# A change to a kernel

A Trainium2 kernel in raw Bass. Each change is traced through the code before it is run; then its result is given, and at the end why.

## The inputs

From the reference program:

~~~python
D_MODEL = 1024
BATCH = 1
SEQ = 1024
DEPTH = 2
DEC_BATCH = 8
DEC_SEQ = 1
PAST_LEN = 256
PAGE_SIZE = 128
N_EVEN = (DEPTH + 1) // 2
N_ODD = DEPTH // 2
MIX_WIDTH = D_MODEL
A_WIDTH = MIX_WIDTH // 2
A_GROUPS = 4
A_GROUP_DIM = A_WIDTH // A_GROUPS
A_CHUNK = 128
B_HEADS = 4
B_HEAD_DIM = (MIX_WIDTH // 2) // B_HEADS
B_WIDTH = B_HEADS * B_HEAD_DIM
B_CONV = 4
B_CHUNK = 64
C_HEADS = 8
C_HEAD_DIM = MIX_WIDTH // (2 * C_HEADS)
C_VDIM = 2 * C_HEAD_DIM
C_QBLOCK = 128
D_FF = ((8 * D_MODEL // 3 + 127) // 128) * 128
FFN_CONV = 3
EPS = 1e-6
EVEN_IN = 2 * A_WIDTH + 4 * B_WIDTH + 2 * B_HEADS
EVEN_SPLITS = [A_WIDTH, 2 * A_WIDTH, 2 * A_WIDTH + 3 * B_WIDTH, 2 * A_WIDTH + 4 * B_WIDTH, 2 * A_WIDTH + 4 * B_WIDTH + B_HEADS]
ODD_IN = 3 * MIX_WIDTH
kernel_name = "hybrid_gmlp_gdn_diffattn_step"
~~~

The reference program's inputs, by name, type and shape:

~~~text
x_prompt: float32 [1, 1024, 1024]
x_sample: float32 [8, 1, 1024]
cache_k: float32 [1, 20, 128, 8, 2, 64]
cache_v: float32 [1, 20, 128, 8, 128]
page_table: int32 [8, 2]
state_gdn: float32 [1, 8, 4, 128, 128]
state_gdn_conv: float32 [1, 8, 3, 1536]
state_ffn_conv: float32 [2, 8, 2, 2816]
norm_mix_pre: float32 [2, 1024]
norm_mix_post: float32 [2, 1024]
norm_ffn_pre: float32 [2, 1024]
norm_ffn_post: float32 [2, 1024]
w_in_even: float32 [1, 1024, 3080]
a_v_norm: float32 [1, 512]
a_w_s: float32 [1, 4, 128, 128]
a_b_s: float32 [1, 4, 128]
b_conv_w: float32 [1, 4, 1536]
b_a_log: float32 [1, 4]
b_dt_bias: float32 [1, 4]
b_out_norm: float32 [1, 128]
w_out_even: float32 [1, 1024, 1024]
w_in_odd: float32 [1, 1024, 3072]
c_lambda: float32 [1, 4, 64]
c_subln: float32 [1, 128]
w_out_odd: float32 [1, 1024, 1024]
w_ffn_gate: float32 [2, 1024, 2816]
w_ffn_up: float32 [2, 1024, 2816]
w_ffn_conv: float32 [2, 3, 2816]
b_ffn_conv: float32 [2, 2816]
w_ffn_down: float32 [2, 2816, 1024]
~~~

## The kernel

This version passes the check below. Parts that the changes do not touch are left out, as marked.

~~~python
import math
from contextlib import ExitStack
import numpy as np
import concourse.bass as bass
from concourse import mybir
ALU = mybir.AluOpType
ACT = mybir.ActivationFunctionType
F32 = mybir.dt.float32
F32R = mybir.dt.float32r
I32 = mybir.dt.int32
AX_X = mybir.AxisListType.X
P = 128
D = 1024
KD = D // P
PROMPT = 1024
SAMPLES = 8
TOK = PROMPT + SAMPLES
CH = TOK // 3
NCHUNK = PROMPT // P
# ... lines 20 to 22 left out
HEADS_B = 4
# ... lines 24 to 29 left out
C_ID, C_INCL, C_STRICT, C_ONE = 0, 128, 256, 384
# ... lines 31 to 72 left out
        first = C_HEAD + HEAD_COLS * h
        c[:, first], c[:, first + 1], c[:, first + 2] = slopes[h], -slopes[h], 64.0 ** -0.5 / slopes[h]
    return c
class Steps:
    def __init__(self, eng, sem, base=0):
        self.eng, self.sem, self.base, self.n = eng, sem, base, 0
# ... lines 79 to 100 left out
def ones_times(pe, T, r, src, first=True, last=True):
    for c in range(3):
        ins = pe.matmul(T.ps[:, 3 * r + c, 0:CH], T.con[:, C_ONE:C_ONE + P], src[:, c * CH:(c + 1) * CH],
                        start=first, stop=last)
    return ins
def rsqrt_of(act, steps, out, sums, scale, eps_col):
    steps.done(act.activation(out, sums, ACT.Ln, scale=scale, bias=eps_col))
    return act.activation(out, out, ACT.Exp, scale=-0.5)
ROOT_TABLES = "natural_log_exp_and_others"
class TileSquares:
    def __init__(self, sem, T, bufs):
        self.T, self.bufs = T, bufs
        self.squared, self.summed = [sem("squared0"), sem("squared1")], [sem("summed0"), sem("summed1")]
    def scalar(self, act, m, n, r):
        act.wait_ge(self.summed[r], n)
        act.activation(self.bufs[r], one(self.T.acc, m), ACT.Square).then_inc(self.squared[r], 1)
# ... lines 117 to 120 left out
class WeightFeed:
    SLOTS = 4
    def __init__(self, nc, T, name, matrices, column, buf, half):
        sem = lambda n: nc.alloc_semaphore(name + n)
# ... lines 125 to 130 left out
        self.column, self.buf, self.half = column, buf, half
# ... lines 132 to 139 left out
    def hi_half(self, act, j, i):
        act.wait_ge(self.landed[self.buf(j)], 16 * i + 16)
        act.wait_ge(self.made[j], i)
        act.activation(self.slot_h[j], self.source(j), ACT.Copy).then_inc(self.hi[j], 1)
    def lo_half(self, pool, j, i):
        pool.wait_ge(self.hi[j], i + 1)
        pool.tensor_tensor(self.slot_l[j], self.source(j), self.slot_h[j], ALU.subtract).then_inc(self.lo[j], 1)
# ... lines 147 to 181 left out
def stage_project(nc, T, name, source, feed, m_tiles, out_scratch=None, tail=None, conv=None, summed=True):
# ... lines 183 to 185 left out
    PAD = 3
    with ExitStack() as ctx:
        sb = lambda n, s, d=F32: ctx.enter_context(nc.sbuf_tensor(name + n, s, d))
        sem = lambda n: nc.alloc_semaphore(name + n)
# ... lines 190 to 203 left out
        if conv is not None:
# ... lines 205 to 210 left out
            conved, silued, kept = sem("conved"), sem("silued"), sem("kept")
# ... lines 212 to 219 left out
        with nc.Block() as block:
            @block.sync
            def _(sp):
                def store(j, i, convolved, acted):
                    if out_scratch is not None:
                        if convolved:
                            sp.wait_ge(silued, BODY * (i - c0) + j + 1)
                            src = cv[:, j % 2, :]
                        elif acted is not None:
                            sp.wait_ge(activated[j], acted)
                            src = out[:, j % 2, PAD:]
                        else:
                            sp.wait_ge(moved[j], i + 1)
                            src = out[:, j % 2, PAD:]
# ... lines 234 to 264 left out
            def _(pool):
# ... lines 266 to 291 left out
                if tail is not None:
                    pool.wait_ge(hi[0], n_iter + 1)
                    pool.tensor_tensor(slot_l[0], traw, slot_h[0], ALU.subtract).then_inc(lo[0], 1)
            @block.scalar
            def _(act):
# ... lines 297 to 303 left out
                def iteration(i, convolved, after):
                    for j in range(BODY):
# ... lines 306 to 308 left out
                        if convolved:
                            act.wait_ge(conved, BODY * (i - 1 - c0) + j + 1)
                            act.activation(cv[:, j % 2, :], cv[:, j % 2, :], ACT.Silu).then_inc(silued, 1)
# ... lines 312 to 321 left out
                for j in range(BODY):
                    if conv is not None:
                        activate(j, n_iter - 1, conv.AFTER)
                    if tail is not None and j == 0:
                        act.wait_ge(t_in, 32)
                        act.wait_ge(made[0], n_iter)
                        act.activation(slot_h[0], traw, ACT.Copy).then_inc(hi[0], 1)
# ... lines 329 to 413 left out
def stage_out_ffn(nc, T, name, layer, out_feed, x_scratch, rows_of_gain, feed, w_down, w_conv, b_conv, state, out_prompt,
# ... lines 415 to 418 left out
    with ExitStack() as ctx:
        sb = lambda n, s, d=F32: ctx.enter_context(nc.sbuf_tensor(name + n, s, d))
        sem = lambda n: nc.alloc_semaphore(name + n)
# ... lines 422 to 443 left out
        cut = lambda t, k, c: t[:, k, CH * c:CH * c + CH]
# ... lines 445 to 447 left out
        sq = [third(gate[:, 2:2 + TOK], n) for n in range(2)]
# ... lines 449 to 464 left out
        was_scaled, n_hi, n_lo, x_out, act_own = sem("was_scaled"), sem("n_hi"), sem("n_lo"), sem("x_out"), sem("act_own")
# ... lines 466 to 490 left out
        with nc.Block() as block:
            @block.sync
            def _(sp):
# ... lines 494 to 528 left out
                for cols, dst in rows:
                    for first, src in ((0, state[layer].rearrange("b j c -> (b j) c")), (2 * SAMPLES, w_conv),
                                       (2 * SAMPLES + 3, b_conv)):
                        sp.dma_start(dst[first:first + src.shape[0], :], src[:, cols]).then_inc(rows_in, 16)
# ... lines 533 to 555 left out
                for cols, src in rows:
                    sp.dma_start(out_prompt[layer, 0][:, cols], src[0:2, :]).then_inc(out_done, 16)
                    sp.dma_start(out_sample[layer, :, 1, cols], src[2:KEEP, :]).then_inc(out_done, 16)
# ... lines 559 to 594 left out
            def _(act):
                steps = Steps(act, act_own)
                def input_hi(k, c):
                    act.activation(cut(T.hh, k, c), cut(T.acc, k, c), ACT.Copy).then_inc(o_hi, 1)
                def weight_hi(m):
                    act.wait_ge(w_in[m % 4], 16 * (m // 4) + 16)
                    act.activation(w_h[m], w_raw[m % 4], ACT.Copy).then_inc(w_hi, 1)
                def square(c, m):
                    n = KD * c + m
                    if c:
                        act.wait_ge(unit_made, n + 1)
                        act.activation(cut(T.acc, m, c), unit(c, m), ACT.Copy).then_inc(moved, 1)
# ... lines 607 to 615 left out
                    act.activation(dst, cut(T.acc, m, c), ACT.Square).then_inc(squared, 1)
# ... lines 617 to 621 left out
                def square_x(c, k):
# ... lines 623 to 638 left out
                    act.activation(dst, cut(T.acc, k, c), ACT.Square).then_inc(x_squared, 1)
# ... lines 640 to 644 left out
                def next_hi(c, k):
                    act.wait_ge(was_scaled, KD * c + k + 1)
                    act.activation(cut(T.hh, k, c), scaled[k % 2], ACT.Copy).then_inc(n_hi, 1)
                def split(s, g):
                    feed.hi_half(act, s, g)
# ... lines 650 to 652 left out
                def first_gate(c):
# ... lines 654 to 658 left out
                    act.activation(gate[:, 2 + CH * c:2 + CH * c + CH], T.ps[:, c, 0:CH], ACT.Copy).then_inc(
                        first_in if c < 2 else gate_in, 1)
                def tile(t, g):
# ... lines 662 to 664 left out
                    act.activation(chunks(gate[:, 2:2 + TOK]), region(T.ps, 0), ACT.Copy).then_inc(gate_in, 1)
# ... lines 666 to 670 left out
                def split_down(g):
                    act.wait_ge(in_d, 16 * g + 16)
                    act.wait_ge(made_d, KD * g)
                    act.activation(down_h, raw_d, ACT.Copy).then_inc(hi_d, 1)
# ... lines 675 to 697 left out
                def end_square(n):
# ... lines 699 to 708 left out
                    act.activation(dst, cut(T.acc, m, c), ACT.Square).then_inc(squared, 1)
# ... lines 710 to 714 left out
                def end_square_x(c, k):
# ... lines 716 to 727 left out
                    act.activation(dst, cut(T.acc, k, c), ACT.Square).then_inc(x_squared, 1)
# ... lines 729 to 733 left out
                def end_hi(c, k):
                    act.wait_ge(was_scaled, NX + KD * c + k + 1)
                    act.activation(cut(T.hh, k, c), scaled[k % 2], ACT.Copy).then_inc(n_hi, 1)
                def query_hi(m):
# ... lines 738 to 742 left out
                    act.activation(q_h[m], queries.raw[m % 4], ACT.Copy).then_inc(q_hi, 1)
                def move_query(q):
# ... lines 745 to 748 left out
                    act.activation(cut(T.acc, m, c), end_bank(NX + q), ACT.Copy).then_inc(q_moved, 1)
# ... lines 750 to 798 left out
                act.wait_ge(n_lo, NX)
# ... lines 800 to 811 left out
                for b in keep_order:
                    act.activation(end_kept(b), flat[:, 512 * b:min(512 * b + 512, FF)], ACT.Copy).then_inc(keep_moved, 1)
# ... lines 814 to 854 left out
                if closing is not None:
# ... lines 856 to 861 left out
                    for t in (0, 1, 2, 3, 4, 5, 7):
# ... lines 863 to 865 left out
                        act.activation(y[t % 4], y_set(t), ACT.Copy).then_inc(y_moved, 1)
            @block.gpsimd
            def _(pool):
                def split(s, g):
                    feed.lo_half(pool, s, g)
# ... lines 871 to 874 left out
                def group(g, more):
# ... lines 876 to 880 left out
                    pool.tensor_tensor(down_l, raw_d, down_h, ALU.subtract).then_inc(lo_d, 1)
# ... lines 882 to 885 left out
                    elif queries is not None:
                        for m in range(2):
                            pool.wait_ge(q_hi, m + 1)
                            pool.tensor_tensor(q_l[m], queries.raw[m], q_h[m], ALU.subtract).then_inc(q_lo, 1)
# ... lines 890 to 893 left out
            def _(pe):
                def ones(dst, src, first=True, last=True):
# ... lines 896 to 911 left out
                def post_sum(c):
# ... lines 913 to 915 left out
                    ones(post, sum1[c % 2]).then_inc(post_made, 1)
                def second_sum(c):
# ... lines 918 to 920 left out
                    ones(second, sum2).then_inc(second_made, 1)
                def last_sum(k):
# ... lines 923 to 925 left out
                    ones(second, last_sq[k % 4], k == 0, k == KD - 1).then_inc(second_made, 1)
                def first_unit(s, c):
                    pe.wait_ge(lo[s], 1)
                    for k in range(KD):
                        pe.wait_ge(n_lo, KD * c + k + 1)
# ... lines 931 to 970 left out
                def end_sum(c):
# ... lines 972 to 974 left out
                    ones(end_post[c], sum1[c]).then_inc(post_made, 1)
                def end_last(m):
# ... lines 977 to 979 left out
                    ones(end_post[2], end_sq[(2 * KD + m) % 4], m == 0, m == KD - 1).then_inc(post_made, 1)
                def end_first_x(k):
                    pe.wait_ge(x_squared, NX + k + 1)
                    ones(second, x_first[k % 2], k == 0, k == KD - 1).then_inc(second_made, 1)
                def end_sum_x(c):
                    pe.wait_ge(rooted2, 3 + c)
                    pe.wait_ge(x_added, X_ADDS + 7 * c)
                    ones(second, x_sum[c]).then_inc(second_made, 1)
                def query(q):
# ... lines 989 to 997 left out
                    for k in range(KD):
                        if m == 0:
                            pe.wait_ge(n_lo, NX + KD * c + k + 1)
# ... lines 1001 to 1101 left out
            def _(dve):
                def input_lo(k, c):
                    dve.wait_ge(o_hi, (k + 1) if c == 0 else KD + 2 * k + c)
                    dve.tensor_tensor(cut(T.hl, k, c), cut(T.acc, k, c), cut(T.hh, k, c), ALU.subtract).then_inc(o_lo, 1)
                def move(c, m):
# ... lines 1107 to 1110 left out
                    dve.tensor_copy(cut(T.acc, m, c), unit(c, m)).then_inc(moved, 1)
                def add(c, m):
# ... lines 1113 to 1115 left out
                    dve.tensor_tensor(sum1[c % 2], sum1[c % 2], sq[m % 2], ALU.add).then_inc(added, 1)
# ... lines 1117 to 1131 left out
                def scale(c, k):
# ... lines 1133 to 1135 left out
                    if n >= 2:
                        dve.wait_ge(n_lo, n - 1)
# ... lines 1138 to 1140 left out
                def next_lo(c, k):
                    dve.wait_ge(n_hi, KD * c + k + 1)
                    dve.tensor_tensor(cut(T.hl, k, c), scaled[k % 2], cut(T.hh, k, c), ALU.subtract).then_inc(n_lo, 1)
# ... lines 1144 to 1162 left out
                def split(steps, t, g):
                    dve.wait_ge(multiplied, 2 * g + t + 1)
                    steps.done(dve.tensor_copy(ah[:, t, :], conv[:]))
                    dve.tensor_tensor(al[:, t, :], conv[:], ah[:, t, :], ALU.subtract).then_inc(a_ready, 1)
                    dve.wait_ge(a_ready, 2 * g + t + 1)
# ... lines 1168 to 1190 left out
                def weight_lo(m):
                    dve.wait_ge(w_hi, m + 1)
                    dve.tensor_tensor(w_l[m], w_raw[m % 4], w_h[m], ALU.subtract).then_inc(w_lo, 1)
# ... lines 1194 to 1221 left out
                def end_scale(c, k):
# ... lines 1223 to 1226 left out
                    if n >= 2:
                        dve.wait_ge(n_lo, NX + n - 1)
                    dve.scalar_tensor_tensor(out=scaled[k % 2], in0=cut(T.acc, k, c), scalar=T.gain[:, k, 1:2], in1=sum2,
                                             op0=ALU.mult, op1=ALU.mult).then_inc(was_scaled, 1)
                def end_lo(c, k):
                    dve.wait_ge(n_hi, NX + KD * c + k + 1)
                    dve.tensor_tensor(cut(T.hl, k, c), scaled[k % 2], cut(T.hh, k, c), ALU.subtract).then_inc(n_lo, 1)
# ... lines 1234 to 1239 left out
                def query_lo(m):
                    dve.wait_ge(q_hi, m + 1)
                    dve.tensor_tensor(q_l[m], queries.raw[m % 4], q_h[m], ALU.subtract).then_inc(q_lo2, 1)
# ... lines 1243 to 1296 left out
                dve.wait_ge(n_lo, NX)
# ... lines 1298 to 1341 left out
                    dve.wait_ge(y_turned, 9)
                    dve.tensor_copy(ys, T.ps[0:SAMPLES, 6:8, :].rearrange("p b n -> p (b n)")).then_inc(y_moved2, 1)
def open_trunk(nc, ctx):
# ... lines 1345 to 1351 stand in the diff
    T.gain = sb("gain", [P, KD, 8])
    T.acc = sb("acc", [P, KD, TOK])
    T.sqsum = sb("sqsum", [P, TOK])
    return T
class split_weights:
    def __init__(self, nc, T, name, columns):
        self.ctx, self.nc, self.T, self.name, self.columns = ExitStack(), nc, T, name, columns
    def __enter__(self):
        self.T.wh = self.ctx.enter_context(self.nc.sbuf_tensor(self.name + "wh", [P, self.columns], F32R))
# ... lines 1361 to 1371 stand in the diff
    return made
HOLDERS = []
class split_pair:
    def __init__(self, nc, T, name):
        self.ctx, self.nc, self.T, self.name = ExitStack(), nc, T, name
    def __enter__(self):
        self.T.pair_base = self.nc.sbuf_base
        self.T.hh = self.ctx.enter_context(self.nc.sbuf_tensor(self.name + "hi", [P, KD, TOK], F32R))
        self.T.hl = self.ctx.enter_context(self.nc.sbuf_tensor(self.name + "lo", [P, KD, TOK], F32R))
    def __exit__(self, *exc):
        return self.ctx.__exit__(*exc)
def over(ap, n):
    return ap.unsqueeze(1).to_broadcast([ap.shape[0], n, ap.shape[-1]])
def per_column(ap, w):
    return ap.unsqueeze(2).to_broadcast([ap.shape[0], ap.shape[1], w])
class TileFeed:
    SLOTS = 2
    def __init__(self, nc, T, name, w, tiles, column):
        sem = lambda n: nc.alloc_semaphore(name + n)
# ... lines 1391 to 1393 left out
    def slots(self, nc, ctx, name):
        self.slot_h, self.slot_l = ([ctx.enter_context(nc.sbuf_tensor(f"{name}{n}{b}", [P, KD, P], F32R))[:]
# ... lines 1396 to 1400 left out
    def hi_half(self, act, n, loads):
        act.wait_ge(self.landed[n % 2], 16 * loads)
        act.activation(self.slot_h[n % 2], self.raw[n % 2], ACT.Copy).then_inc(self.hi, 1)
    def lo_half(self, pool, n):
        pool.wait_ge(self.hi, n + 1)
        pool.tensor_tensor(self.slot_l[n % 2], self.raw[n % 2], self.slot_h[n % 2], ALU.subtract).then_inc(self.lo, 1)
E_V, E_U, E_CONV, E_GATES, E_Z, E_TILES = 0, 4, 8, 20, 21, 25
def even_column(n):
    first = ((E_V, 4), (E_U, 0), (E_CONV, 8), (E_GATES, 24), (E_Z, 20))
    start, tile = [f for f in first if f[0] <= n][-1]
    return P * (tile + n - start)
class TokenRows:
    def __init__(self, nc, ctx, T, qkv, pre, gain_rows, x_prompt, x_sample, gains):
        sem = lambda n: nc.alloc_semaphore("tr_" + n)
        self.T, self.x_prompt, self.x_sample, self.gains = T, x_prompt[0], x_sample.rearrange("b s d -> (b s) d"), gains
        lent = qkv[:].rearrange("p m n -> p (m n)")
# ... lines 1417 to 1421 left out
        self.halves = [T.acc[:, 0:4, :], qkv[:, 0:4, :]]
        self.sums = ctx.enter_context(nc.sbuf_tensor("tr_sums", [P, 2, NCHUNK + 1], F32))
        self.ident_in, self.rest_in, self.broadcast, self.small_in = (
            sem(n) for n in "ident_in rest_in broadcast small_in".split())
# ... lines 1426 to 1441 left out
    def sync_small(self, sp):
        sp.dma_start(self.raw[NCHUNK], self.x_sample).then_inc(self.small_in, 16)
        for n, g in enumerate(self.gains):
            sp.dma_start(self.gain_in[2 * n:2 * n + 2, :], g).then_inc(self.small_in, 16)
    def scalar_root(self, act, t):
        n, steps = self.rows(t), Steps(act, self.own, 2 * t)
        total, root = self.sums[0:n, 0, t:t + 1], self.sums[0:n, 1, t:t + 1]
        self.landed(act, t)
        steps.done(act.activation(self.T.sqsum[0:n, 0:D], self.raw[t], ACT.Square, accum_out=total))
        steps.done(act.activation(root, total, ACT.Ln, scale=1.0 / D, bias=self.T.eps[0:n, :]))
        act.activation(root, root, ACT.Exp, scale=-0.5).then_inc(self.rooted, 1)
    def vector_norm(self, dve, t):
# ... lines 1454 to 1459 left out
        dve.scalar_tensor_tensor(out=self.normed[t], in0=self.raw[t], scalar=self.sums[0:n, 1, t:t + 1],
                                 in1=self.gain_rows[0:n, :], op0=ALU.mult, op1=ALU.mult).then_inc(self.norm_done, 1)
    def tensor_raw(self, pe, t):
        self.landed(pe, t)
        for half in range(2):
            if t > 0:
                pe.wait_ge(self.raw_moved[half], t)
            if t == NCHUNK:
                for k in range(KD):
                    src = (self.raw[t], self.gain_in)[half]
                    ins = pe.transpose(self.T.ps[:, 6 + half, 8 * k:8 * k + 8], src[:, P * k:P * k + P], self.T.ident[0:8, 0:8])
            else:
                for k in range(4):
                    ins = pe.transpose(self.T.ps[:, 6 + half, P * k:P * k + P],
                                       self.raw[t][:, P * (4 * half + k):P * (4 * half + k) + P], self.T.ident)
            ins.then_inc(self.raw_turned, 1)
    def tensor_normed(self, pe, t):
        pe.wait_ge(self.norm_done, t + 1)
        n = self.rows(t)
        for half in range(2 if t < NCHUNK else 1):
            if t > 0:
                pe.wait_ge(self.lo, 2 * t - 1 + half)
            for k in range(4 if t < NCHUNK else KD):
                ins = pe.transpose(self.T.ps[:, 4 + half, n * k:n * k + n],
                                   self.normed[t][:, P * (4 * half + k):P * (4 * half + k) + P], self.T.ident[0:n, 0:n])
            ins.then_inc(self.turned, 1)
    def split_view(self, t, half):
        if t == NCHUNK:
            return self.T.ps[:, 4, 0:8 * KD].rearrange("p (k n) -> p k n", n=SAMPLES), slice(0, KD)
        return self.T.ps[:, 4 + half, :].rearrange("p (k n) -> p k n", n=P), slice(4 * half, 4 * half + 4)
    def scalar_split(self, act, t):
        for half in range(2 if t < NCHUNK else 1):
            src, k = self.split_view(t, half)
            act.wait_ge(self.turned, 2 * t + half + 1)
            act.activation(self.T.hh[:, k, self.columns(t)], src, ACT.Copy).then_inc(self.hi, 1)
    def vector_split(self, dve, t):
        for half in range(2 if t < NCHUNK else 1):
            src, k = self.split_view(t, half)
            dve.wait_ge(self.hi, 2 * t + half + 1)
            dve.tensor_tensor(self.T.hl[:, k, self.columns(t)], src, self.T.hh[:, k, self.columns(t)], ALU.subtract
                              ).then_inc(self.lo, 1)
    def vector_raw(self, dve, t):
# ... lines 1502 to 1504 left out
        else:
            for part in range(2):
                src = self.T.ps[:, 6, 32 * part:32 * part + 32].rearrange("p (k n) -> p k n", n=SAMPLES)
                ins = dve.tensor_copy(self.halves[part][:, :, self.columns(t)], src)
        ins.then_inc(self.raw_moved[0], 1)
    def scalar_raw(self, act, t):
        act.wait_ge(self.raw_turned, 2 * t + 2)
        if t < NCHUNK:
            out, src = self.halves[1][:, :, self.columns(t)], self.T.ps[:, 7, :].rearrange("p (k n) -> p k n", n=P)
        else:
            out, src = self.T.gain[:], self.T.ps[:, 7, 0:64].rearrange("p (k n) -> p k n", n=8)
        act.activation(out, src, ACT.Copy).then_inc(self.raw_moved[1], 1)
    def store(self, sp, x_scratch):
        xs = x_scratch.rearrange("(k p) n -> k p n", p=P)
        for half in range(2):
            sp.wait_ge(self.raw_moved[half], NCHUNK + 1)
# ... lines 1521 to 1524 left out
def stage_even(nc, T, tokens, x_scratch, feed, qkv, gates, w_conv, conv_state, conv_prompt, conv_sample, v_gain, w_s, b_s, chunk_v,
               a_log, dt_bias, consts, ready):
    G, M, TAPS, PAD = 4, 3 * HEADS_B, 4, 3
    ROWS, KEEP = 3 * SAMPLES + 4, 3 + SAMPLES
    last_step = E_TILES
    with ExitStack() as ctx:
# ... lines 1531 to 1536 stand in the diff
        rest = 2048 + 3 * TOK
        prm = T.wraw[:, rest:rest + M * ROWS].rearrange("p (t r) -> p t r", r=ROWS)
        last = T.wraw[:, rest + M * ROWS:rest + M * (ROWS + KEEP)].rearrange("p (t r) -> p t r", r=KEEP)
# ... lines 1540 to 1542 left out
        used = [G * TOK]
        lent = qkv[:].rearrange("p m n -> p (m n)")
        def borrow(width):
            first = used[0]
# ... lines 1547 to 1553 stand in the diff
        w00, gain, sm = borrow(G), borrow(G), four(borrow(G * SAMPLES))
        cv, incl = T.sqsum[0:SAMPLES, 0:G * P], T.con[:, C_INCL:C_INCL + P]
        u, v = T.acc[:, 0:G, :], T.acc[:, G:2 * G, :]
        hr = slice(32, 32 + HEADS_B)
# ... lines 1558 to 1563 stand in the diff
        v_squared, v_summed, v_logged, v_rooted, v_normed = (
            sem(n) for n in "v_squared v_summed v_logged v_rooted v_normed".split())
        turned, vt_moved, mixed_made, mix_moved, mix_own = (
            sem(n) for n in "turned vt_moved mixed_made mix_moved mix_own".split())
        cv_turned, cv_moved, cv_out = sem("cv_turned"), sem("cv_moved"), sem("cv_out")
        n_squared, n_summed, n_logged, n_rooted, n_scaled = (
            sem(n) for n in "n_squared n_summed n_logged n_rooted n_scaled".split())
# ... lines 1571 to 1577 left out
        cut = lambda ap, c: ap[:, c * CH:(c + 1) * CH]
        loads = lambda n: n // 2 + 1 + (n % 2 == 0 and n >= E_GATES)
        sums = T.ps[:, 4:7, 0:CH]
# ... lines 1581 to 1586 left out
        with nc.Block() as block:
            @block.sync
            def _(sp):
# ... lines 1590 to 1600 left out
                sp.dma_start(T.con[:, P:512], consts[:, P:512]).then_inc(x.rest_in, 16)
# ... lines 1602 to 1640 left out
            def _(pe):
# ... lines 1642 to 1644 left out
                def times(n, c, k, first, final):
                    for m, (w, h) in enumerate(((feed.slot_h, T.hh), (feed.slot_h, T.hl), (feed.slot_l, T.hh))):
                        ins = pe.matmul(bank(n, c), w[n % 2][:, k, :], cut(h[:, k, :], c),
                                        start=first and m == 0, stop=final and m == 2)
# ... lines 1649 to 1688 left out
                def tile(n):
                    pe.wait_ge(feed.lo, n + 1)
                    for c in range(3):
                        free(n, c)
# ... lines 1693 to 1701 stand in the diff
                        pe.wait_ge(vt_moved, c - 1)
                    for g in range(G):
                        ins = pe.transpose(T.ps[:, 6 + c % 2, P * g:P * g + P], v[:, g, P * c:P * c + P], T.ident)
# ... lines 1705 to 1714 left out
                for n in range(1, E_TILES):
                    if n > 1:
                        tile(n)
                    if n == 1:
                        for half in range(2):
                            pe.wait_ge(x.raw_moved[half], NCHUNK + 1)
                        pe.wait_ge(rows_in, 32)
                        for t in range(M):
                            ins = pe.transpose(T.ps[:, 7, ROWS * t:ROWS * t + ROWS], small_rows[:, P * t:P * t + P],
# ... lines 1724 to 1733 stand in the diff
                        for g in range(G):
                            ins = pe.transpose(T.ps[:, 7, P * g:P * g + P], wn[:, g, :], T.ident)
                        ins.then_inc(w_turned, 1)
# ... lines 1737 to 1746 left out
                            mix(c)
                    for c in (2 * (n - 8), 2 * (n - 8) + 1):
                        if 0 <= c < NCHUNK:
# ... lines 1750 to 1761 stand in the diff
                        for t in range(M):
                            ins = pe.transpose(kept_flat[:, P * t:P * t + P], last[:, t, :], T.ident)
                        ins.then_inc(k_turned, 1)
            @block.scalar
            def _(act):
                def take_unit(n, c):
# ... lines 1768 to 1770 left out
                    act.activation(cut(T.acc[:, row, :], c), bank(n, c), function).then_inc(act_took, 1)
# ... lines 1772 to 1796 left out
                for s in range(1, last_step + 1):
# ... lines 1798 to 1813 left out
                    if convolved(s - 2):
                        m = s - 2 - E_CONV
                        act.wait_ge(conved, m + 1)
                        act.activation(qkv[:, m, :], qkv[:, m, :], ACT.Silu).then_inc(silued, 1)
# ... lines 1818 to 1826 stand in the diff
                        act.wait_ge(v_logged, 1)
                        act.activation(v_rstd, v_rstd, ACT.Exp, scale=-0.5).then_inc(v_rooted, 1)
                    for c in (2 * (s - 9), 2 * (s - 9) + 1):
                        if 0 <= c < NCHUNK:
                            act.wait_ge(turned, c + 1)
# ... lines 1832 to 1837 stand in the diff
                        if m >= 2:
                            act.wait_ge(n_scaled, m - 1)
# ... lines 1840 to 1851 stand in the diff
                        act.activation(gates[0:HEADS_B, :], gates[0:HEADS_B, :], ACT.Sigmoid)
                        act.wait_ge(g1, 1)
                        steps.done(act.activation(t1[hr, :], t1[hr, :], ACT.Exp, scale=-1.0))
                        steps.note(act.activation(t1[hr, :], t1[hr, :], ACT.Ln, bias=T.one[hr, :]))
# ... lines 1856 to 1858 left out
            def _(dve):
                def move(n):
                    t = n - E_CONV
                    for c in range(3):
# ... lines 1863 to 1865 left out
                        if n == E_GATES:
                            dve.tensor_copy(cut(gates[:], c), T.ps[0:64, (3 * n + c) % 4, 0:CH]).then_inc(dve_took, 1)
                        else:
                            dve.tensor_copy(pre[:, n % 2, PAD + c * CH:PAD + (c + 1) * CH], bank(n, c)).then_inc(dve_took, 1)
                def convolve(steps, n):
# ... lines 1871 to 1873 left out
                    src, cv_p, cv_s = pre[:, n % 2, :], qkv[:, m, 0:PROMPT], qkv[:, m, PROMPT:TOK]
                    dve.wait_ge(dve_took, 3 * m + 3)
                    steps.note(dve.tensor_scalar(cv_p, src[:, 0:PROMPT], tap[0], None, ALU.mult))
                    steps.done(dve.tensor_scalar(cv_s, st[0], tap[0], None, ALU.mult))
                    for j in range(1, TAPS - 1):
                        steps.note(dve.scalar_tensor_tensor(out=cv_p, in0=src[:, j:j + PROMPT], scalar=tap[j], in1=cv_p,
# ... lines 1880 to 1882 left out
                    dve.scalar_tensor_tensor(out=qkv[:, m, :], in0=src[:, PAD:], scalar=tap[TAPS - 1], in1=qkv[:, m, :],
# ... lines 1884 to 1906 left out
                split(2)
                for t in range(3, NCHUNK):
                    norm(t + 1)
# ... lines 1910 to 1915 stand in the diff
                        dve.wait_ge(rows_turned, 1)
                        dve.tensor_copy(prm, T.ps[:, 7, 0:M * ROWS].rearrange("p (t r) -> p t r", r=ROWS)).then_inc(prm_done, 1)
                        dve.memset(pre[:, :, 0:PAD], 0.0)
                    if s == 4:
                        dve.wait_ge(x.rest_in, 16)
                        dve.wait_ge(w_turned, 1)
                        dve.tensor_tensor(wt, four(T.ps[:, 7, :]), over(incl, G), ALU.mult).then_inc(w_masked, 1)
                    if s == 7:
                        dve.wait_ge(v_rooted, 1)
                        for g in range(G):
                            dve.scalar_tensor_tensor(out=v[:, g, :], in0=v[:, g, :], scalar=gain[:, g:g + 1], in1=v_rstd,
# ... lines 1927 to 1946 left out
                    if 15 <= s <= 22:
# ... lines 1948 to 1950 left out
                        dve.scalar_tensor_tensor(out=qkv[:, m, :], in0=qkv[:, m, :], scalar=factor, in1=rstd[m % 2],
# ... lines 1952 to 1971 left out
            def _(pool):
                for n in range(2):
                    feed.lo_half(pool, n)
                for s in range(1, last_step + 1):
# ... lines 1976 to 1979 left out
                            pool.wait_ge(feed.lo, s + 2)
                            pool.memset(feed.raw[0], 0.0).then_inc(t_zero, 1)
                    if convolved(s - 1):
# ... lines 1983 to 1988 stand in the diff
        self.block = T.sqsum[:, 512:512 + (LEVELS + 1) * BLOCK + 8]
        self.masks = self.block[:, 0:LEVELS * BLOCK].rearrange("p (l n) -> p l n", l=LEVELS)
        self.ident = self.block[:, LEVELS * BLOCK:(LEVELS + 1) * BLOCK]
        self.own = self.block[:, (LEVELS + 1) * BLOCK:]
        self.sel = T.wraw[0:64, 5632:6144].rearrange("p (h n) -> p h n", h=HEADS_B)
    def load(self, sp):
        sp.dma_start(self.block, self.consts[:, C_BLOCK:C_END]).then_inc(self.landed, 16)
        for half in range(2):
            sp.dma_start(self.sel[32 * half:32 * half + 32],
                         self.consts[32 * half:32 * half + 32, C_SEL + 512 * half:C_SEL + 512 * half + 512]
                         .rearrange("p (h n) -> p h n", h=HEADS_B)).then_inc(self.landed, 16)
def stage_delta(nc, T, qkv, gates, ready, state_out, state_in, sample_out, g_out, first_weights):
# ... lines 2001 to 2004 left out
    with ExitStack() as ctx:
        sb = lambda n, s, d=F32: ctx.enter_context(nc.sbuf_tensor("gd_" + n, s, d))
        sem = lambda n: nc.alloc_semaphore("gd_" + n)
# ... lines 2008 to 2039 left out
        Q = lambda c, h: qkv[:, h, cols(c)]
        K = lambda c, h: qkv[:, H + h, cols(c)]
        V = lambda c, h: qkv[:, 2 * H + h, cols(c)]
# ... lines 2043 to 2055 left out
        with nc.Block() as block:
            @block.tensor
            def _(pe):
                def spread_gates(c):
# ... lines 2060 to 2067 left out
                    for h in heads:
                        for half in range(2):
                            r = slice(32 * half, 32 * half + 32)
                            pe.matmul(bank[1 - half][:, h, :], sel[r, h, :], gates[r, cols(c)],
# ... lines 2072 to 2309 left out
            def _(dve):
# ... lines 2311 to 2332 left out
                def first(c):
                    dve.wait_ge(masked, c + 1)
                    dve.tensor_tensor(ttc[:, c % 3], over(ident[:], H), am[:, c % 2, 0], ALU.subtract).then_inc(first_tt, 1)
# ... lines 2336 to 2338 left out
                def update(c, l):
# ... lines 2340 to 2344 left out
                    dve.tensor_tensor(tc[:, c % 3], tc[:, c % 3], small[5], ALU.subtract).then_inc(updated, 1)
# ... lines 2346 to 2479 left out
            def _(act):
# ... lines 2481 to 2497 left out
                def take_keys(c):
# ... lines 2499 to 2501 left out
                    act.activation(kbe[:, c % 3], bank[3], ACT.Copy).then_inc(k_taken, 1)
                def take_values(c):
                    act.wait_ge(v_turned, c + 1)
                    act.activation(qkv[:, 2 * H:3 * H, cols(c)], bank[2], ACT.Copy).then_inc(v_taken, 1)
                def move_p1(c, l):
                    act.wait_ge(p1_made, (SMALL - 1) * c + l)
                    act.activation(p1[:], small[4], ACT.Copy).then_inc(p1_moved, 1)
# ... lines 2509 to 2513 left out
                def move_p6(c):
                    act.wait_ge(p6_made, c + 1)
                    act.activation(p6[rows(2, 2)], wide[rows(2, 2)], ACT.Copy).then_inc(p6_moved, 1)
                def move_w2(c):
                    act.wait_ge(w2_made, c + 1)
                    act.activation(w2[:, c % 2], bank[7], ACT.Copy, scale=-1.0).then_inc(w2_moved, 1)
# ... lines 2520 to 2536 left out
                def sample_rows(b):
                    act.wait_ge(kq_s_made, 2 * b + 2)
                    act.activation(kq_rows[:, 4 * b:4 * b + 4, :], bank[6 + b], ACT.Copy).then_inc(kq_s_moved, 1)
                def sample_take():
                    act.wait_ge(s_turned, 1)
                    act.activation(ktut[:], T.ps[:, 0, 0:2 * P], ACT.Copy).then_inc(s_taken, 1)
# ... lines 2543 to 2635 left out
def mixer_even(nc, T, x_t, tokens, ins, outs, consts, first_weights):
    with ExitStack() as ctx:
        qkv = ctx.enter_context(nc.sbuf_tensor("qkv", [P, 3 * HEADS_B, TOK], F32))
# ... lines 2639 to 2699 left out
def stage_heads(nc, T, weights, samples, consts, nlam, subln_cols, subln_rows, c_lambda, c_subln, page_table, k_out, v_out,
# ... lines 2701 to 2720 left out
    with ExitStack() as ctx:
        sb = lambda n, s, d=F32: ctx.enter_context(nc.sbuf_tensor("at_" + n, s, d))
        sem = lambda n: nc.alloc_semaphore("at_" + n)
# ... lines 2724 to 2790 left out
        with nc.Block() as block:
# ... lines 2792 to 2853 left out
            def _(pe):
# ... lines 2855 to 2873 left out
                def turn_kv(g, n):
# ... lines 2875 to 2879 left out
                    src = kv[n // 2]
# ... lines 2881 to 2993 left out
                def sample_output():
# ... lines 2995 to 2999 left out
                    pe.matmul(T.ps[:, 1, 0:J], T.con[:, C_ONE:C_ONE + P], ssq, start=True, stop=True).then_inc(ss_made, 1)
# ... lines 3001 to 3019 left out
            def _(act):
                def hi_weights(b, g):
                    act.wait_ge(w_landed[b], 16 * g + 16)
                    act.wait_ge(unit_made, UNITS * (g - 1) + 3 * b + 3)
                    act.activation(slot_h[b][:], raw[b], ACT.Copy).then_inc(w_hi[b], 1)
                def move_v(g, c):
# ... lines 3026 to 3028 left out
                    act.activation(vin[:, c * CH:(c + 1) * CH], unit_bank, ACT.Copy).then_inc(v_moved, 1)
                def take_columns(h, p):
                    act.activation(cur[:, p, :], table[:, bass.ds(h * HEAD_COLS, HEAD_COLS)], ACT.Copy).then_inc(cur_done, 1)
                def split_hi(h, p, n):
                    cols = slice(HALF * n, HALF * n + HALF)
                    act.activation(kh[:, cols], kin[:, cols], ACT.Copy).then_inc(hi_done, 1)
# ... lines 3035 to 3040 left out
                def take_kv(g, n):
                    act.wait_ge(kv_turned, 4 * g + n + 1)
                    dst = (kt, vt)[n // 2]
                    act.activation(dst[:, 4 * (n % 2):4 * (n % 2) + 4, :], T.ps[:, 7, :].rearrange("p (t e) -> p t e", t=4),
                                   ACT.Copy).then_inc(kv_taken, 1)
# ... lines 3046 to 3051 left out
                def square(h, p, i):
                    act.wait_ge(o_moved, NQ * h + i + 1)
                    act.wait_ge(squared, NQ * h + i)
                    act.activation(junk[:], o[:, p, i, :], ACT.Square, accum_out=ms[:, p, i:i + 1]).then_inc(squared, 1)
# ... lines 3056 to 3079 left out
                def take_output(h, n):
                    act.wait_ge(o_turned, 2 * h + n + 1)
                    act.sem_inc(act_free, 1)
                    act.activation(T.acc[:, bass.ds(h, 1), 512 * n:512 * n + 512].rearrange("p a n -> p (a n)"),
                                   T.ps[:, 7, :], ACT.Copy).then_inc(o_taken, 1)
                def head(h, p, more, more2, first):
                    for i in range(NQ):
# ... lines 3087 to 3112 left out
                        if i in (5, 6) and not more:
                            act.wait_ge(rows_turned, i - 4)
                            act.activation(row_out[i - 5], row_banks, ACT.Copy).then_inc(rows_moved, 1)
# ... lines 3116 to 3125 left out
                def start():
                    act.preload_act_table_set(ROOT_TABLES)
                    for b in range(2):
                        act.wait_ge(w_landed[b], 16)
                        act.activation(slot_h[b][:], raw[b], ACT.Copy).then_inc(w_hi[b], 1)
# ... lines 3131 to 3138 left out
                    for c in range(3):
                        act.wait_ge(unit_made, 3 + c + 1)
                        act.activation(vin[:, c * CH:(c + 1) * CH], unit_bank, ACT.Copy).then_inc(v_moved, 1)
# ... lines 3142 to 3148 left out
            def _(dve):
# ... lines 3150 to 3156 left out
                def split_lo(h, p, n):
# ... lines 3158 to 3160 left out
                    dve.tensor_tensor(kl[:, cols], kin[:, cols], kh[:, cols], ALU.subtract).then_inc(lo_done, 1)
# ... lines 3162 to 3290 left out
                def start():
                    own = Steps(dve, lam_own)
                    dve.wait_ge(w_hi[0], 1)
                    dve.tensor_tensor(slot_l[0][:], raw[0], slot_h[0][:], ALU.subtract).then_inc(w_lo[0], 1)
# ... lines 3295 to 3300 left out
                    dve.scalar_tensor_tensor(out=nlam, in0=lsum[:, 1:2], scalar=-LAM_INIT, in1=lsum[:, 0:1], op0=ALU.add,
                                             op1=ALU.subtract).then_inc(lam_done, 1)
# ... lines 3303 to 3360 left out
        T = open_trunk(nc, ctx)
# ... lines 3362 to 3395 left out
    arrays, ins, outs = {}, {}, {}
# ... lines 3397 to 3399 left out
        ins[name] = nc.dram_tensor(f"in_{name}", a.shape, mybir.dt.from_np(a.dtype), kind="ExternalInput").ap()
    arrays["in_constants"] = shape_constants()
    consts = nc.dram_tensor("in_constants", [P, C_END], F32, kind="ExternalInput").ap()
    for name, shape in _OUTS:
# ... lines 3404 to 3407 left out
~~~

## The check

Each version is built for the chip and then run in the instruction-level simulator with its race detector on. The run must end, and the outputs must be finite and agree with the reference within bounds. A version can fail by a data race, a semaphore race, a deadlock, NaN or inf, wrong values, a read of memory that it has not written, or a refusal by the build. The simulator fills memory that was never written with NaN and refuses most reads of bytes that still belong to an earlier tile.

## Change 1, to the kernel above

~~~diff
--- before.py
+++ after.py
@@ -1345,7 +1345,9 @@
     T = Trunk()
     sb = lambda n, s, d=F32: ctx.enter_context(nc.sbuf_tensor(n, s, d))
     T.ps = ctx.enter_context(nc.psum_tensor("ps", [P, 8, 512], F32))
+    T.wraw_base = nc.sbuf_base
     T.wraw = sb("wraw", [P, 6144])
+    T.con_base = nc.sbuf_base
     T.con, T.eps = sb("con_sb", [P, 512]), sb("eps", [P, 1])
     T.ident = T.con[:, C_ID:C_ID + P]
     T.one = sb("one", [P, 1])
@@ -1361,11 +1363,11 @@
         self.T.wl = self.ctx.enter_context(self.nc.sbuf_tensor(self.name + "wl", [P, self.columns], F32R))
     def __exit__(self, *exc):
         return self.ctx.__exit__(*exc)
-def placed_again(nc, base, shapes):
+def placed_again(nc, base, shapes, dtype=F32):
     kept, nc.sbuf_base = nc.sbuf_base, base
     made = []
     for name, shape in shapes:
-        holder = nc.sbuf_tensor(name, shape, F32)
+        holder = nc.sbuf_tensor(name, shape, dtype)
         HOLDERS.append(holder)
         made.append(holder.__enter__()[:])
     nc.sbuf_base = kept
@@ -1531,6 +1533,8 @@
         sb = lambda n, s, d=F32: ctx.enter_context(nc.sbuf_tensor("ev_" + n, s, d))
         sem = lambda n: nc.alloc_semaphore("ev_" + n)
         pre, rstd1, col = sb("pre", [P, 2, PAD + TOK]), sb("rstd", [P, TOK]), sb("col", [P, 3])
+        ones, = placed_again(nc, T.con_base + 4 * C_ONE, [("ev_ones", [P, P])], F32R)
+        sq_lo, sq_hi = placed_again(nc, T.wraw_base + 4 * 2048, [("ev_sq_lo", [P, TOK]), ("ev_sq_hi", [P, TOK])], F32R)
         x = TokenRows(nc, ctx, T, qkv, pre, rstd1, *tokens)
         wide = lambda n: T.wraw[:, 2048 + TOK * n:2048 + TOK * n + TOK]
         sq, rstd = [wide(0), wide(1)], [wide(2), rstd1[:]]
@@ -1547,7 +1551,7 @@
             used[0] += width
             assert used[0] <= M * TOK
             return lent[:, first:first + width]
-        v_sq, v_rstd = [borrow(TOK), borrow(TOK)], borrow(TOK)
+        v_rstd = borrow(TOK)
         four = lambda ap: ap.rearrange("p (g n) -> p g n", g=G)
         vt, mixed = ([four(borrow(G * P)) for _ in range(2)] for _ in range(2))
         wn, wt, bias = (four(borrow(G * P)) for _ in range(3))
@@ -1558,6 +1562,7 @@
         dx, t1, t2, reset = sq[0], sq[1], rstd[0], rstd[1]
         unit_made, act_took, dve_took = sem("unit_made"), sem("act_took"), sem("dve_took")
         rows_in, rows_turned, prm_done, conv_own = sem("rows_in"), sem("rows_turned"), sem("prm_done"), sem("conv_own")
+        ones_done, v_hi, v_lo, n_hi, n_lo = (sem(n) for n in "ones_done v_hi v_lo n_hi n_lo".split())
         conved, silued, kept, k_turned, k_moved, k_out = (
             sem(n) for n in "conved silued kept k_turned k_moved k_out".split())
         par_in, w_turned, w_masked = sem("par_in"), sem("w_turned"), sem("w_masked")
@@ -1693,9 +1698,11 @@
                         for k in range(KD):
                             ins = times(n, c, k, k == 0, k == KD - 1)
                         ins.then_inc(unit_made, 1)
-                def add_sums(src, first, final):
-                    for c in range(3):
-                        ins = pe.matmul(sums[:, c, :], T.con[:, C_ONE:C_ONE + P], cut(src, c), start=first, stop=final)
+                def add_sums(first, final):
+                    for half, src in enumerate((sq_hi, sq_lo)):
+                        for c in range(3):
+                            ins = pe.matmul(sums[:, c, :], ones, cut(src, c), start=first and half == 0,
+                                            stop=final and half == 1)
                     return ins
                 def turn(c):
                     if c >= 2:
@@ -1724,10 +1731,10 @@
                                                T.ident[0:ROWS, 0:ROWS])
                         ins.then_inc(rows_turned, 1)
                     if 2 <= n <= 5:
-                        pe.wait_ge(v_squared, n - 1)
+                        pe.wait_ge(v_lo, n - 1)
                         if n == 2:
-                            pe.wait_ge(x.rest_in, 16)
-                        add_sums(v_sq[n % 2], n == 2, n == 5).then_inc(v_summed, 1)
+                            pe.wait_ge(ones_done, 1)
+                        add_sums(n == 2, n == 5).then_inc(v_summed, 1)
                     if n == 3:
                         pe.wait_ge(par_in, 64)
                         pe.wait_ge(prm_done, 1)
@@ -1750,12 +1757,12 @@
                             turn(c)
                     if 13 <= n <= 20:
                         m = n - 13
-                        pe.wait_ge(n_squared, m + 1)
+                        pe.wait_ge(n_lo, m + 1)
                         if m == 0:
                             pe.wait_ge(mix_moved, NCHUNK)
                         else:
                             pe.wait_ge(n_logged, m)
-                        add_sums(sq[m % 2], True, True).then_inc(n_summed, 1)
+                        add_sums(True, True).then_inc(n_summed, 1)
                     if n == 22:
                         pe.wait_ge(kept, M)
                         pe.wait_ge(n_logged, 2 * HEADS_B)
@@ -1818,9 +1825,11 @@
                     if 2 <= s <= 5:
                         g = s - 2
                         act.wait_ge(act_took, over_by(g + 1))
-                        if g >= 2:
-                            act.wait_ge(v_summed, g - 1)
-                        act.activation(v_sq[g % 2], v[:, g, :], ACT.Square).then_inc(v_squared, 1)
+                        if g >= 1:
+                            act.wait_ge(v_summed, g)
+                        act.activation(sq[0], v[:, g, :], ACT.Square).then_inc(v_squared, 1)
+                        act.wait_ge(v_squared, g + 1)
+                        act.activation(sq_hi, sq[0], ACT.Copy).then_inc(v_hi, 1)
                     if s == 6:
                         act.wait_ge(v_summed, G)
                         act.activation(chunks(v_rstd), sums, ACT.Ln, scale=1.0 / (G * P), bias=T.eps[:]).then_inc(v_logged, 1)
@@ -1832,6 +1841,14 @@
                             if c >= 2:
                                 act.wait_ge(mixed_made, c - 1)
                             act.activation(vt[c % 2], four(T.ps[:, 6 + c % 2, :]), ACT.Copy).then_inc(vt_moved, 1)
+                    if 13 <= s <= 20:
+                        m = s - 13
+                        act.wait_ge(silued, m + 1)
+                        if m >= 1:
+                            act.wait_ge(n_summed, m)
+                        act.activation(sq[0], qkv[:, m, :], ACT.Square).then_inc(n_squared, 1)
+                        act.wait_ge(n_squared, m + 1)
+                        act.activation(sq_hi, sq[0], ACT.Copy).then_inc(n_hi, 1)
                     if 14 <= s <= 21:
                         m = s - 14
                         act.wait_ge(n_summed, m + 1)
@@ -1840,12 +1857,6 @@
                         act.activation(chunks(rstd[m % 2]), sums, ACT.Ln, bias=T.eps[:]).then_inc(n_logged, 1)
                         act.wait_ge(n_logged, m + 1)
                         act.activation(rstd[m % 2], rstd[m % 2], ACT.Exp, scale=-0.5).then_inc(n_rooted, 1)
-                    if 13 <= s <= 20:
-                        m = s - 13
-                        act.wait_ge(silued, m + 1)
-                        if m >= 2:
-                            act.wait_ge(n_summed, m - 1)
-                        act.activation(sq[m % 2], qkv[:, m, :], ACT.Square).then_inc(n_squared, 1)
                     if s == 23:
                         steps = Steps(act, g_act)
                         act.wait_ge(dve_took, 3 * (E_GATES - E_CONV) + 3)
@@ -1910,6 +1921,8 @@
                     raw(t + 1)
                     split(t)
                 split(NCHUNK)
+                dve.wait_ge(x.rest_in, 16)
+                dve.tensor_copy(ones, T.con[:, C_ONE:C_ONE + P]).then_inc(ones_done, 1)
                 conv_steps = Steps(dve, conv_own)
                 for s in range(1, last_step + 1):
                     if s == 2:
@@ -1983,6 +1996,12 @@
                         m = s - 1 - E_CONV
                         pool.wait_ge(dve_took, 3 * m + 3)
                         pool.tensor_copy(last[:, m, :], pre[:, (s - 1) % 2, PROMPT:PAD + TOK]).then_inc(kept, 1)
+                    if 2 <= s <= 5:
+                        pool.wait_ge(v_hi, s - 1)
+                        pool.tensor_tensor(sq_lo, sq[0], sq_hi, ALU.subtract).then_inc(v_lo, 1)
+                    if 13 <= s <= 20:
+                        pool.wait_ge(n_hi, s - 12)
+                        pool.tensor_tensor(sq_lo, sq[0], sq_hi, ALU.subtract).then_inc(n_lo, 1)
 class DeltaConstants:
     def __init__(self, nc, T, consts):
         self.landed, self.loads, self.consts = nc.alloc_semaphore("gd_const_in"), 3, consts
~~~

### Trace

1. The diff in order.
 - `open_trunk` records `T.wraw_base` and `T.con_base`; `placed_again` takes a dtype.
 - `stage_even` places `ones` (F32R) over con columns 384..512, `sq_lo` at wraw column 2048, and `sq_hi` after it.
 - The two `v_sq` borrows go; later borrows in `lent` move down by 2064 columns.
 - New semaphores: `ones_done, v_hi, v_lo, n_hi, n_lo`.
 - PE: `add_sums` does six F32R matmuls into banks 4 to 6; its waits become `v_lo`, `ones_done`, `n_lo`.
 - ACT: square into `sq[0]`, then a copy to `sq_hi`. The 13..20 block moves ahead of the 14..21 block.
 - DVE: makes `ones` in place. Pool: `sq_lo = sq[0] - sq_hi`.

2. Addresses. `wide(0)` is wraw 2048..3080 and `wide(1)` is 3080..4112. One row is 1032*4 = 4128 bytes, 129 times 32, so with 32-byte placement `sq_lo` is exactly `sq[0]` and `sq_hi` is exactly `sq[1]`. `rstd[0]` is 4112..5144; `prm` and `last` end at 5144 + 12*39 = 5612, below `sel` at 5632. The Pool subtraction is therefore in place, each element at its own address and of equal size. `ones` lies exactly over `T.con[:, C_ONE:C_ONE + P]`, and 1.0 survives rounding, so later F32 readers see the same ones.

3. Are the operands legal? Copy from F32 to F32R on ACT and a Pool subtract into F32R are the forms in `feed.hi_half` and `feed.lo_half`. The matmul has both operands F32R, 344 columns, output in one bank per c, as in `times`. No Pool operand is in PSUM. `ones` is written by a DVE copy, which `split` in the FFN also does into `ah`. None of these forms is new.

4. Do the accumulation flags work? For half 0, each c starts its own bank when `first`; half 1 never starts. In the first sum, g = 0 starts and g = 3 stops. In the second, each m starts on hi and stops on lo. The Trainium skill's PSUM page says a first matmul clears bits over its whole bank; here each bank holds one open group, so no partial sum is lost. hi plus lo keeps nearly the fp32 square, and the ones are exact.

5. First chain by hand, g = 0. ACT at s=2 writes `sq[0]`, `v_squared`=1, waits 1, copies to `sq_hi`, `v_hi`=1. Pool at s=2 waits `v_hi` 1 and writes `sq_lo`, `v_lo`=1. PE at n=2 waits `v_lo` 1 and `ones_done` 1, giving `v_summed`=1. For g = 1, ACT waits `v_summed` 1 before overwriting either buffer; this covers PE's reads and, through `v_lo`, Pool's write. At g = 3 it waits 3, PE n=5 waits `v_lo` 4, and s=6 waits `v_summed` 4. ACT's own square-to-copy dependency has its wait.

6. Can the tighter single buffer deadlock? ACT step s waits for the PE sum at n = s-1, which needs ACT and Pool step s-1. PE does `tile(n)` before that sum, so weight slots and banks from tile n do not hang on it. Pool's visible step s needs `v_hi` s-1 from ACT step s. The left-out heads of the ACT and Pool steps cannot be read, but the printed lines form no cycle.

7. Second chain. At s=13, m = 0: no `n_summed` wait, but s=6 already waited for all v sums. `n_hi`=1, Pool gives `n_lo`=1, PE n=13 waits it and `mix_moved` 8. At s=14 ACT waits `n_summed` 1, squares m = 1, then does Ln for m = 0, `n_logged`=1; PE n=14 needs `n_lo` 2 and `n_logged` 1. Both precede it. Had the old order stayed it would work too. Last: s=20, m = 7, waits `n_summed` 7; PE n=20 waits `n_lo` 8; s=21 waits `n_summed` 8.

8. Do later users of `dx`, `t1` collide? `sq[0]` is now read by PE at m = 7 as well. ACT passed `n_summed` 8 at s=21 before `n_rooted` 8. The DVE lines for `dx` are left out; the visible scaling at s=22 handles m = 7 and needs the root made after that sum.

9. Removed wait: PE's `x.rest_in` 16 at n == 2. DVE waits the same value before making `ones`, and PE waits `ones_done`. The masking by `incl` keeps its own `x.rest_in` wait.

10. Shifted borrows. `v_rstd` is now 4128..5160 (row 4), `vt` 5160..6184, `mixed` 6184..7208, `wn` 7208..7720, `wt` 7720..8232, `bias` to 8744, small ones to 8784. Convolution m writes row m at about s = 9 + m. Row 4 at s=13 is after the read of `v_rstd` at s=7. Row 5 at s=14 must follow the PE reads of `vt`. Transposes run at n=8..11 and `vt` copies at s=9..12; PE at n=13 waits `mix_moved` 8. The DVE mixing lines are left out, so this order is not fully shown; mixing placed by s=13 on DVE would close it.

11. At the early end, parameter loads move to lower columns of the borrowed area. If row tiles lie upwards from 4128, they now overlap earlier-consumed tiles, so a wait that served the old place serves the new one. The tile placement is left out.

12. wraw 2048..4112 is now written from s=2, formerly s=13. Could `small_rows` or a token row be there? Their placement is left out. Token rows are finished by then: `scalar_split` waits `turned` through the last tile. PE transposes `small_rows` at n == 1, before `tile(2)`; whether ACT s=2 is behind that cannot be seen.

13. Semaphores grow by five; the total cannot be formed.

14. Weighing: the visible chains close in value, order and layout. The riskiest new access is ACT's overwrite of `sq[0]`, aliasing `sq_lo`, closed by `act.wait_ge(v_summed, g)` and `act.wait_ge(n_summed, m)`. The remaining doubt is a race through the earlier use of wraw or the shifted `vt`. The forecast is a pass.

Verdict before the run: it passes the check (chance of passing: 77 in 100).

### Result

The version read memory that it had not written, or went out of bounds.

~~~text
RuntimeError: Attempt to read data for sbuf tensor con_sb (id: 7) accessed memory that's potentially conflicting with
  - ev_ones (line 1372, 
~~~

## Trying a fix

The message names a read through `con_sb` of bytes that belong to `ev_ones`, made at line 1372 in `placed_again`; its tail and the reading instruction are cut off. `ones, = placed_again(nc, T.con_base + 4 * C_ONE, ...)` puts `ev_ones` over con columns 384..512, and the new `dve.tensor_copy(ones, T.con[:, C_ONE:C_ONE + P])` hands those bytes to it. Later stages, such as `stage_heads`, still read the constant through `T.con`; a read in one of these is likely the refused one. Equal values, on which step 2 rests, do not return ownership. A repair can write the columns back through `T.con` after PE's last use of `ones`. A fresh 512-byte tile risks the space total. The squares over `T.wraw` are rewritten before each printed read.

~~~diff
--- before.py
+++ after.py
@@ -1770,4 +1770,5 @@
                             ins = pe.transpose(kept_flat[:, P * t:P * t + P], last[:, t, :], T.ident)
                         ins.then_inc(k_turned, 1)
+                pe.wait_ge(ones_done, 2)
             @block.scalar
             def _(act):
@@ -1958,4 +1959,7 @@
                     if convolved(s - 1):
                         convolve(conv_steps, s - 1)
+                    if s == 22:
+                        dve.wait_ge(n_summed, 2 * HEADS_B)
+                        dve.tensor_copy(T.con[:, C_ONE:C_ONE + P], ones).then_inc(ones_done, 1)
                     if 15 <= s <= 22:
                         m = s - 15
~~~

`n_summed` 8 follows every matmul that reads `ones`, so the copy back races with none, and `con_sb` owns its columns again before PE leaves the stage. The eighth sum does not need DVE step 22, and PE waits for count 2 only after its last tile, so no cycle is visible. No space or semaphore is added. The remaining risks are a hidden earlier reader of the constant, the first in-place copy, and a second fault in the borrowed areas. Chance of passing: 70 in 100.

The patched version passed the check.

The run confirms that a write back under `con_sb` satisfies the check; it does not name the refused reader, and the patched version was not run on a chip. The copy stores ones over ones, so it quiets the check without changing a value, at the price of a DVE copy and a PE wait that no run tested alone. "rewritten before each printed read" is unproven for `t1`, over `sq_hi`: its write is left out.

## Why change 1 failed

The rule is the check's own: most reads of bytes that belong to another tile are refused, whatever they hold. Before the change the load `sp.dma_start(T.con[:, P:512], consts[:, P:512])` and every printed read of those constants used one name, `T.con`, so ownership never moved. A chip would likely not be harmed (not run): the copy writes each element, a one by its use, back to its own address.

The trace in hindsight. Step 2 went wrong where it closed with "1.0 survives rounding, so later F32 readers see the same ones". It tested the value and assumed that an equal value makes the read acceptable, while the check goes by the name under which bytes were last written.

Listing the later readers would have shown it: in the failing version no printed line writes those columns as `con_sb` after the copy.

Step 14 repeated the error when it said that the chains close in "layout", and it named the `sq[0]` and `sq_lo` alias as the riskiest access. There ACT writes `sq[0]` again as `wraw` before each Pool read, and that alias stands in the patched version. So do the shifted borrows of step 10 and the `wraw` reuse of step 12.

To carry over. When a second tensor is placed over a live one, list every later read under the old name and find a write under that name, over the bytes read, between the second tensor's last write to them and that read. Equal bytes do not satisfy this checker.
